# A change to a kernel

A Trainium2 kernel in raw Bass. Each change is traced through the code before it is run; then its result is given, and at the end why.

## The inputs

From the reference program:

~~~python
D_MODEL = 1024
BATCH = 1
SEQ = 512
DEPTH = 2
N_MIXERS = 2
ALPHA = (2 * DEPTH) ** 0.25
BETA = (8 * DEPTH) ** -0.25
LN_EPS = 1e-5
N_A = (DEPTH + 1) // 2
N_B = DEPTH // 2
D_FF = 2816
ML_HEADS = 4
ML_DQK = D_MODEL // (2 * ML_HEADS)
ML_DV = D_MODEL // ML_HEADS
ML_QK = ML_HEADS * ML_DQK
ML_PROJ = 2 * ML_QK + 2 * D_MODEL + 4 * ML_HEADS
CHUNK = 64
HEAD_DIM = 64
N_Q_HEADS = D_MODEL // HEAD_DIM
N_KV_HEADS = 4
GROUP = N_Q_HEADS // N_KV_HEADS
WINDOW = 128
BLOCK = 128
AT_PROJ = (N_Q_HEADS + 2 * N_KV_HEADS) * HEAD_DIM
MASK_VALUE = -1e30
HG_HEADS = 4
HG_DIM = 128
HG_WIDTH = HG_HEADS * HG_DIM
HG_CHUNK = 64
NSA_HEADS = 8
NSA_KV_HEADS = 2
NSA_GROUP = NSA_HEADS // NSA_KV_HEADS
NSA_DIM = 64
NSA_WIDTH = NSA_HEADS * NSA_DIM
NSA_KV_WIDTH = NSA_KV_HEADS * NSA_DIM
CMP_LEN = 32
CMP_STRIDE = 16
CMP_HIDDEN = 256
SLC_LEN = 64
SLC_TOP = 16
SLC_QBLOCK = 32
WINDOW_2 = 512
SWA_QBLOCK = 128
N_BRANCH = 3
MIX_WIDTH = HG_WIDTH + NSA_WIDTH
ROPE_THETA = 10000.0
def setup_inputs(seed=0):
    out = dict(first_inputs(seed))
    for name, value in second_inputs(seed + 1).items():
        if name != "x":
            out[name + "_2"] = value
    return out
def setup_inputs(seed=0):
    import zlib
    import numpy as np
    out = dict(_drawn_inputs(seed))
    spreads = {}
    factors = {'ml_norm_g': 8.0,
     'at_sink': 8.0,
     'hg_lb_logits_2': 8.0,
     'q_gain_2': 7.082,
     'k_gain_2': 7.718,
     'cmp_pe_k_2': 7.852}
    for name, (base, spread) in spreads.items():
        noise = np.random.default_rng([zlib.crc32(name.encode()), seed]).standard_normal(out[name].shape)
        drawn = base * np.exp(spread * noise) if base else spread * noise
        out[name] = __import__('jax').numpy.asarray(drawn.astype(out[name].dtype))
    for name, factor in factors.items():
        out[name] = (out[name] * factor).astype(out[name].dtype)
    return out
~~~

## The kernel

This version passes the check below. Parts that the changes do not touch are left out, as marked.

~~~python
from contextlib import ExitStack
import numpy as np
import concourse.bass as bass
from concourse import mybir
P = 128
T = 512
D = 1024
KD = D // P
FF = 2816
KF = FF // P
ALPHA = 4 ** 0.25
LN_EPS = 1e-5
RMS_EPS = 1e-6
NEG = -1e30
UT = 8
NRAW = 4
NW = 4
# ... lines 18 to 23 stand in the diff
PRE = 6
POST = 14
PAIRS = (POST - PRE) // 2
OUT_ORDER = (1, 5, 2, 6, 3, 7, 4)
HAND = ("A11", "S1", "A12", "S2", "S4", "S3", "A22")
REST = {"S1": 5, "S2": 6, "S4": 7}
QUARTER = {"A11": (0, 0), "A12": (1, 0), "S3": (0, 1), "A22": (1, 1)}
PRODUCTS = {1: ("A11", "B11", 0, True), 2: ("A12", "B21", 0, False), 3: ("S4", "B22", 2, False), 4: ("A22", "T4", 1, False),
            5: ("S1", "T1", 2, True), 6: ("S2", "T2", 1, False), 7: ("S3", "T3", 1, False)}
FORM_AT = {"A11": (0, 0), "A12": (0, 1), "S1": (1, 0), "S2": (1, 1), "S4": (2, 0), "A22": (2, 1), "S3": (3, None)}
ALU = mybir.AluOpType
ACT = mybir.ActivationFunctionType
AX = mybir.AxisListType.X
F32 = mybir.dt.float32
F32R = mybir.dt.float32r
U32 = mybir.dt.uint32
ADD, SUB, MULT, MAX, MIN = ALU.add, ALU.subtract, ALU.mult, ALU.max, ALU.min
EXP, SQUARE, SQRT, COPY, IDENT, SILU, SIGM, LN, ABS, TANH = (
    ACT.Exp, ACT.Square, ACT.Sqrt, ACT.Copy, ACT.Identity, ACT.Silu, ACT.Sigmoid, ACT.Ln, ACT.Abs, ACT.Tanh)
# ... lines 43 to 45 left out
V_SINK = 16
# ... lines 47 to 83 left out
    at, spans = 0, {}
# ... lines 85 to 89 left out
class Tally:
# ... lines 91 to 97 left out
    def up(self, name, *key, by=1):
        self.n[name] = self.n.get(name, 0) + by
        self.value[name, key] = self.n[name]
        return self.sem(name), by
    def also(self, name, *key):
        self.value[name, key] = self.n[name]
    def at(self, name, *key):
        return self.sem(name), self.value[name, key] if self.known else 1
# ... lines 106 to 112 left out
def f32(ap):
    return ap.bitcast(F32)
# ... lines 115 to 124 left out
class Chip:
    def __init__(self, nc, ctx, xin, xtin, wst, vec, row, tab, mats_in, gain, out):
        self.nc, self.xin, self.xtin, self.wst, self.vec, self.row, self.tab = nc, xin, xtin, wst, vec, row, tab
        self.mats_in, self.gain, self.out = mats_in, gain, out
        self.tally = Tally(lambda name: ctx.enter_context(nc.semaphore(name)))
        self.up, self.at, self.also = self.tally.up, self.tally.at, self.tally.also
        sb = self.sb = lambda name, shape, dt=F32, scope=ctx: scope.enter_context(nc.sbuf_tensor(name, shape, dt))
        self.ps = ctx.enter_context(nc.psum_tensor("ps", [P, 8, 512], F32))
        self.raw = [sb(f"raw{i}", [P, UT * P]) for i in range(NRAW)]
        self.whi = [sb(f"whi{i}", [P, UT * P], F32R) for i in range(NW)]
        self.wlo = [sb(f"wlo{i}", [P, UT * P], F32R) for i in range(NW)]
        self.xr = sb("xr", [P, 4, D])
        sb("pad0", [P, 48])
        self.xx = sb("xx", [P, 2 * KD * T], F32R)
        self.xh, self.xl = [self.xx[:, i * KD * T:(i + 1) * KD * T].rearrange("p (k t) -> p k t", t=T) for i in range(2)]
# ... lines 140 to 143 left out
        self.tmps = sb("tmp", [P, 5, T])
        self.tmp = [self.tmps[:, i, :] for i in range(5)]
# ... lines 146 to 148 left out
        self.source, self.sevens, self.freed, self.read, self.aside = [], [], {}, {}, {}
    def begin(self):
        self.tally.n = {}
        self.nhi = self.nlo = 0
    def bank(self, i):
        return self.ps[:, i, :]
    def col(self, c, n=1):
        return self.vc[:, c:c + n]
    def tabs(self, first, last=None):
        return self.tab[:, SPANS[first][0]:sum(SPANS[last or first])]
    def slot(self, u):
        return (u + 2 * FIRST7 * sum(u >= v for v in self.sevens)) % NW
    def hi(self, a, upto):
        while self.nhi <= min(upto, len(self.source) - 1):
            u = self.nhi
            self.one_hi(a, u)
            self.nhi += 1
    def one_hi(self, a, u):
        a.wait_ge(*self.at(f"raw{u % NRAW}", u))
        if u >= NW:
            a.wait_ge(*self.at(*self.freed.get(u, ("gemm", "unit", u - NW))))
        a.activation(self.whi[self.slot(u)][:, :], self.raw[u % NRAW][:, :], COPY).then_inc(*self.up("whi", u))
    def lo(self, v, upto):
        while self.nlo <= min(upto, len(self.source) - 1):
            u = self.nlo
            self.one_lo(v, u)
            self.nlo += 1
    def one_lo(self, v, u):
        v.wait_ge(*self.at("whi", u))
        v.tensor_tensor(self.wlo[self.slot(u)][:, :], self.raw[u % NRAW][:, :], f32(self.whi[self.slot(u)][:, :]), SUB).then_inc(*self.up("wlo", u))
    def fetch(self, s, u):
        into = self.raw[u % NRAW][:, :]
        if u in self.aside:
            into, event = self.aside[u]
            s.wait_ge(*self.at(*event))
        elif u >= NRAW:
            s.wait_ge(*self.at(*self.read.get(u - NRAW, ("wlo", u - NRAW))))
        s.dma_start(into, self.wst[self.source[u], :, :]).then_inc(*self.up(f"raw{u % NRAW}", u, by=16))
    def stored(self, h, i):
        return self.rows[:, i // 2, T * (i % 2):T * (i % 2) + T] if h else self.tmp[i]
    def w(self, u, j, n=1):
        return self.whi[self.slot(u)][:, j * P:(j + n) * P], self.wlo[self.slot(u)][:, j * P:(j + n) * P]
# ... lines 191 to 195 left out
    def halves(self, t, out, u, j, k, first, last):
        for b in range(2):
            sl = slice(b * HT, b * HT + HT)
            ins = self.three(t, out[:, sl], u, j, self.xh[:, k, sl], self.xl[:, k, sl], first and b == 0, last and b == 1)
        return ins
    def wide(self, t, out, u, k, i):
        sl = slice(i * P, i * P + P)
        wh, wl = self.w(u + k // 2, 4 * (k % 2), 4)
        t.matmul(out, self.xh[:, k, sl], wh, start=k == 0, stop=False)
        t.matmul(out, self.xh[:, k, sl], wl, start=False, stop=False)
        return t.matmul(out, self.xl[:, k, sl], wh, start=False, stop=k == KD - 1)
    def project(self, t, u, b, ks):
        if 0 in ks:
            t.wait_ge(*self.at("wlo", u))
        for k in ks:
            ins = self.halves(t, self.bank(b), u, k, k, k == 0, k == KD - 1)
            if k == KD - 1:
                ins.then_inc(*self.up("gemm", "unit", u))
# ... lines 214 to 254 stand in the diff
    def __init__(self, c, n, kind, by, first, row=None, then=None):
        self.c, self.n, self.kind, self.by, self.row, self.then = c, n, kind, by, row, then
        self.banks = (first, 4 - first)
    def start(self, u0, k):
        self.u0, self.k = u0, k
        self.end = u0 + k
        return self
    def bank(self, h, i):
        return self.c.bank(self.banks[h] + i)
    def turned(self, i, h):
        return self.c.bank(self.banks[0] + (2 * (i % 2) + h if self.kind else i))
    def source(self, i, h):
        z = self.c.z[i % 2] if self.kind == "rms" else self.c.xr[:, i, :]
        return z[:, 4 * P * h:4 * P * h + 4 * P]
# ... lines 269 to 274 left out
    def rows_s(self, s, done):
# ... lines 276 to 280 left out
        for j in range({"ln": 2, "rms": 1, None: 0}[self.kind]):
            r = self.row + 6 * j
            s.dma_start(c.rows[:, j, :], c.row[r:r + 1, :].broadcast_to([P, D])).then_inc(*c.up("rows", n, by=16))
    def tile_t(self, t, h, k, i, act):
# ... lines 285 to 291 left out
        ins = t.matmul(b, xl[:, sl], wh, start=False, stop=k == self.k - 1)
        if k == self.k - 1:
            ins.then_inc(*c.up("gemm", "out", self.n, h, i))
        elif k % 2 and i == 3:
            ins.then_inc(*c.up("gemm", "unit", u))
        if k % 2 and i == 3:
            c.also("gemm", "unit", u)
    def tensor(self, t, act, ready, between=None):
        c, K = self.c, self.k
        for h in range(2):
            whole = K if h == 0 else K - 2 * LAST
            for k in range(whole):
                if k % 2 == 0:
                    t.wait_ge(*c.at("wlo", self.unit(h, k)))
# ... lines 306 to 314 left out
        for i in range(4):
            for k in range(K - 2 * LAST, K):
                if i == 0 and k % 2 == 0:
                    t.wait_ge(*c.at("wlo", self.unit(1, k)))
# ... lines 319 to 328 left out
    def turn_t(self, t, i, h):
# ... lines 330 to 344 left out
        b, x = self.turned(i, h), self.source(i, h)
# ... lines 346 to 351 left out
    def lead_t(self, t, u0, banks):
        c, n = self.c, self.n
        for i in range(2):
            sl = slice(2 * i * P, 2 * i * P + 2 * P)
            t.wait_ge(*c.at("xl", n + 1, 2 * i + 1, 1))
            for m in range(4):
                if i == 0:
                    t.wait_ge(*c.at("wlo", u0 + m))
                for k in range(KD):
                    ins = c.three(t, banks[m][:, sl], u0 + m, k, c.xh[:, k, sl], c.xl[:, k, sl], k == 0, k == KD - 1)
                if i:
                    ins.then_inc(*c.up("gemm", "unit", u0 + m))
# ... lines 364 to 366 left out
    def lead_wide_t(self, t, u0, banks):
        c, n = self.c, self.n
        for part in range(2):
            t.wait_ge(*c.at("xl", n + 1, 2 * part + 1, 1))
            for k in range(KD):
                if part == 0 and k % 2 == 0:
                    t.wait_ge(*c.at("wlo", u0 + k // 2))
                for i in (2 * part, 2 * part + 1):
                    ins = c.wide(t, banks[i], u0, k, i)
                if part and k % 2:
                    ins.then_inc(*c.up("gemm", "unit", u0 + k // 2))
# ... lines 378 to 380 left out
    def add_v(self, v, h, i):
        c, n = self.c, self.n
        x, st = c.xr[:, i, 4 * P * h:4 * P * h + 4 * P], c.st[:, i, :]
        v.wait_ge(*c.at("gemm", "out", n, h, i))
        if n == 0 and h == i == 0:
            v.wait_ge(*c.at("xrin"))
        v.scalar_tensor_tensor(out=x, in0=self.bank(h, i), scalar=self.by, in1=x, op0=MULT, op1=ADD).then_inc(*c.up("res", n, h, i))
# ... lines 388 to 496 left out
    def square_a(self, a, h, i):
# ... lines 498 to 504 left out
        a.activation(c.tmp[4], x, SQUARE, accum_out=st[:, 2 * h:2 * h + 1]).then_inc(*c.up("nsq", n, h, i))
    def root_a(self, a, i):
# ... lines 507 to 515 left out
        a.activation(st[:, 14:15], st[:, 13:14], SQRT, bias=c.col(V_EPS)).then_inc(*c.up("nsd", n, i))
    def again_a(self, a, i):
        c, n = self.c, self.n
        x, st = c.xr[:, i, :], c.st[:, i, :]
        for h in range(2):
# ... lines 521 to 523 left out
            a.activation(c.tmp[4], x[:, 4 * P * h:4 * P * h + 4 * P], SQUARE, accum_out=st[:, 16 + h:17 + h]).then_inc(*c.up("nsq", n, h, i))
        a.wait_ge(*c.at("nsq", n, 1, i))
        a.activation(st[:, 18:19], st[:, 16:17], IDENT, bias=c.col(V_EPS + 1), scale=1.0 / D).then_inc(*c.up("nsq", n, "mean", i))
# ... lines 527 to 614 left out
class Ffn:
    units = 2 * KF + KF + 2
    def __init__(self, c, s, u0, before, nm, hf, hr, tz, zf, es, fb):
        self.c, self.s, self.u0, self.before = c, s, u0, before
# ... lines 619 to 638 left out
    def bank(self, j, i):
        if j >= 2:
            return self.c.bank(4 + (2 * j + i) % 4)
        return self.c.bank(2 * j + i + (self.before.banks[1] if self.before else 0))
# ... lines 643 to 650 left out
        at = HK * (j % 2 if half is None else half)
# ... lines 652 to 663 left out
    def raw(self, j, i):
        return self.c.raw[(self.u0 + 2 * j + i) % NRAW]
    def sources(self, row):
        out = row + 2 * KF
        piece = [[out + h * KF // 2 + (PRE + PAIRS * kh) // 2 + b for b in range(2)] for kh, h in ((0, 0), (0, 1), (1, 0), (1, 1))]
# ... lines 669 to 674 left out
    def hh(self, k):
        slot = k if k < PRE else (k - POST + PRE if k < POST + 4 else k - POST - 4)
# ... lines 677 to 746 left out
    def rows_t(self, t, h, k, i, first=False, last=False, event=None):
# ... lines 748 to 753 left out
        ins = t.matmul(b, hl[:, sl], wh, start=False, stop=last, skip_group_check=added)
        if event:
            ins.then_inc(*c.up("gemm", *event))
    def out_half_t(self, t, n, f, b, p):
# ... lines 758 to 767 left out
        if b:
            self.c.also("prod", self.s, "made", n, p)
# ... lines 770 to 792 left out
    def out_t(self, t):
        c, s, nm = self.c, self.s, self.nm
        n = nm.n
        for h in range(2):
            for k in range(PRE):
                u = self.unit_of(h, k)
                if k % 2 == 0:
                    t.wait_ge(*c.at("wlo", u))
# ... lines 801 to 811 left out
                if last:
                    c.also("gemm", "unit", u)
        self.seven_out_t(t)
        for k in range(POST, KF):
            u, last = self.unit_of(0, k), k == KF - 1
            if k % 2 == 0:
                t.wait_ge(*c.at("wlo", u))
# ... lines 819 to 821 left out
            if last:
                c.also("gemm", "unit", u)
        for i in range(4):
            if i % 2 == 0:
                t.wait_ge(*c.at("g2", s, "out", i // 2))
            for k in range(POST, KF):
                u, last = self.unit_of(1, k), k == KF - 1
                if i == 0 and k % 2 == 0:
                    t.wait_ge(*c.at("wlo", u))
# ... lines 831 to 838 left out
                        nm.turn_t(t, i - 1, 1)
                if (i, k) == (1, KF - 2) and not nm.kind:
                    nm.turn_t(t, 0, 1)
                self.rows_t(t, 1, k, i, False, last, ("out", n, 1, i) if last else ("unit", u) if k % 2 and i == 3 else None)
                if last and i == 3:
                    c.also("gemm", "unit", u)
        if not nm.kind:
            nm.turn_t(t, 3, 1)
    def tensor(self, t):
        c, s, u0 = self.c, self.s, self.u0
        for j in range(FIRST7):
            u = u0 + 2 * j
            if j < 2 and self.before:
                if j == 0:
# ... lines 853 to 864 stand in the diff
                    if k == 0:
                        t.wait_ge(*c.at("wlo", u + i))
                        if j >= 2:
                            t.wait_ge(*(c.at("gated", s, j - 2) if i else c.at("silu", s, j - 2)))
                    ins = c.halves(t, self.bank(j, i), u + i, k, k, k == 0, k == KD - 1)
                    if k == KD - 1:
                        ins.then_inc(*c.up("gemm", "unit", u + i))
        for j in range(FIRST7, KF):
            self.seven_t(t, j)
        self.out_t(t)
    def high_a(self, a, j, r):
        c, s = self.c, self.s
        if j == FIRST7 or r == 3 and j == FIRST7 + 1:
            a.wait_ge(*c.at("gemm", "unit", self.u0 + 2 * FIRST7 - NW + r))
        else:
            a.wait_ge(*c.at("prod", s, j - 2 if r == 3 else j - 1, (2, 6, 4, 7)[r]))
        whi = c.whi[self.tile(r)]
        if r == 0:
            u = self.u0 + 2 * j
            a.wait_ge(*c.at(f"raw{u % NRAW}", u))
            out, x = whi[:, :], self.raw(j, 0)[:, :]
        elif r == 1:
            a.wait_ge(*c.at("sum", s, j, 2))
            out, x = whi[:, :], self.es[:, 0:2, :].rearrange("p a n -> p (a n)")
        elif r == 2:
            a.wait_ge(*c.at("fbin", s, j))
            a.wait_ge(*c.at("sum", s, j, 4))
            out, x = whi[:, :], self.fb[:, :]
# ... lines 893 to 900 left out
    def silu_a(self, a, j):
        c, s = self.c, self.s
        if j < FIRST7:
            a.wait_ge(*c.at("gemm", "unit", self.u0 + 2 * j))
# ... lines 905 to 908 left out
        a.activation(c.tmp[2 + j % 2], self.bank(j, 0) if j < FIRST7 else self.both(j, 0), SILU).then_inc(*c.up("silu", s, j))
    def split_a(self, a, *ks):
        c, s = self.c, self.s
        for k in ks:
# ... lines 913 to 916 left out
            else:
                a.wait_ge(*c.at("gemm", "part", self.nm.n, 1, 3))
            a.wait_ge(*c.at("gated", s, k))
            a.activation(self.hh(k), self.hf[:, k, :], COPY).then_inc(*c.up("hh", s, k))
    def split_v(self, v, *ks):
        c, s = self.c, self.s
        for k in ks:
            v.wait_ge(*c.at("hh", s, k))
            v.tensor_tensor(self.hl(k), self.hf[:, k, :], f32(self.hh(k)), SUB).then_inc(*c.up("hl", s, k))
# ... lines 926 to 930 left out
    def hand_sum_v(self, v, name):
# ... lines 932 to 943 left out
        else:
            v.wait_ge(*c.at("sum", s, "hand", "S2"))
            ins = v.scalar_tensor_tensor(out=out, in0=self.hand_raw("S2"), scalar=-1.0, in1=a12, op0=MULT, op1=SUB)
        ins.then_inc(*c.up("sum", s, "hand", name))
    def hand_low_v(self, v, *names):
        c, s = self.c, self.s
        for name in names:
# ... lines 951 to 953 left out
            v.tensor_tensor(lo, self.hand_raw(name), f32(hi), SUB).then_inc(*c.up("flo", s, "hand", name))
    def out_sum_v(self, v, n, b):
# ... lines 956 to 958 left out
        if n == 1:
            for event in (("flo", s, KF - 1, 1), ("sum", s, KF - 1, 4)) if b else (("flo", s, KF - 1, 2),):
                v.wait_ge(*c.at(*event))
            for i in (u, u + 2):
                v.wait_ge(*c.at(f"raw{i % NRAW}", i))
            ins = v.tensor_tensor(x, w12, w11, SUB)
        elif n == 2:
            v.wait_ge(*c.at("flo", s, "out", 2 + b))
            v.wait_ge(*c.at(f"raw{(u + 6) % NRAW}", u + 6))
            ins = v.tensor_tensor(x, w22, x, SUB)
        elif n == 3:
            v.wait_ge(*c.at(f"raw{(u + 8) % NRAW}", u + 8))
            ins = v.tensor_tensor(x, x, w22, SUB)
        else:
            v.wait_ge(*c.at("sum", s, "out", 2, b))
            v.wait_ge(*c.at("flo", s, "out", 4 + b))
            ins = v.tensor_tensor(w21, w21, x, SUB)
        ins.then_inc(*c.up("sum", s, "out", n, b))
    def out_hi_a(self, a, *fs):
        c, s = self.c, self.s
        for f in fs:
            g, b = f // 2, f % 2
            a.wait_ge(*(c.at("gemm", "unit", self.s0 - NW + f) if f < NW else c.at("prod", s, "used", OUT_ORDER[(f - NW) // 2], b)))
            if g in (1, 3, 5, 6):
                a.wait_ge(*c.at("sum", s, "out", {1: 1, 3: 2, 5: 3, 6: 4}[g], b))
            else:
                u = self.s0 + {0: 0, 2: 4, 4: 6}[g] + b
                a.wait_ge(*c.at(f"raw{u % NRAW}", u))
            a.activation(self.out_form(f)[0][:, :], self.out_from(f), COPY).then_inc(*c.up("fhi", s, "out", f))
    def out_lo_v(self, v, *fs):
        c, s = self.c, self.s
        for f in fs:
            hi, lo = self.out_form(f)
            v.wait_ge(*c.at("fhi", s, "out", f))
            v.tensor_tensor(lo[:, :], self.out_from(f), f32(hi[:, :]), SUB).then_inc(*c.up("flo", s, "out", f))
    def part_v(self, v, h, i):
        c, nm = self.c, self.nm
        v.wait_ge(*c.at("gemm", "part", nm.n, h, i))
# ... lines 997 to 999 left out
        v.scalar_tensor_tensor(out=x, in0=nm.bank(h, i), scalar=nm.by, in1=x, op0=MULT, op1=ADD).then_inc(*c.up("part", nm.n, h, i))
    def out_seed_a(self, a, p):
        c, s = self.c, self.s
        a.wait_ge(*c.at("prod", s, "made", 1, p))
        a.wait_ge(*c.at("part", self.nm.n, 0, 2 * p + 1))
        a.activation(self.abe(p, 1), self.abe(p, 0), COPY, scale=-1.0).then_inc(*c.up("seed", s, "out", p))
    def out_e5_a(self, a, p):
        c, s = self.c, self.s
        a.wait_ge(*c.at("prod", s, "made", 5, p))
        a.wait_ge(*c.at("gated", s, KF - 2 + p))
        a.activation(c.tmp[2 + p], self.abe(p, 2), COPY).then_inc(*c.up("e5", s, "out", p))
    def out_u2c_a(self, a, p):
        c, s = self.c, self.s
        a.wait_ge(*c.at("prod", s, "made", 6, p))
        a.wait_ge(*c.at("g2", s, KF - 2 + p))
        a.wait_ge(*c.at("u2", s, KF - 2 + p))
        a.activation(c.tmp[p], self.abe(p, 1), COPY).then_inc(*c.up("u2c", s, "out", p))
    def out_g2_v(self, v, p):
        c, s = self.c, self.s
        v.wait_ge(*c.at("prod", s, "made", 3, p))
        v.wait_ge(*c.at("u2c", s, "out", p))
        v.scalar_tensor_tensor(out=self.abe(p, 2), in0=c.tmp[p], scalar=-1.0, in1=self.abe(p, 2), op0=MULT, op1=SUB).then_inc(
            *c.up("g2", s, "out", p))
    def out_u2_v(self, v, p):
        c, s = self.c, self.s
        v.wait_ge(*c.at("prod", s, "made", 7, p))
        v.wait_ge(*c.at("e5", s, "out", p))
        v.wait_ge(*c.at("part", self.nm.n, 1, 2 * p + 1))
        v.tensor_tensor(self.abe(p, 3), self.abe(p, 1), c.tmp[2 + p], ADD).then_inc(*c.up("u2", s, "out", p))
# ... lines 1029 to 1060 left out
        c.nhi = self.s0 + 10
# ... lines 1062 to 1112 left out
        c.nlo = self.s0 + 10
# ... lines 1114 to 1121 left out
    def scalar(self, a):
# ... lines 1123 to 1134 left out
        for j in range(FIRST7, KF):
# ... lines 1136 to 1148 left out
            a.activation(c.tmp[j % 2][:, HT:T], self.acc(j, 2), COPY).then_inc(*c.up("e5", s, j))
# ... lines 1150 to 1154 left out
            a.activation(c.tmp[j % 2][:, 0:HT], self.acc(j, 1), COPY).then_inc(*c.up("u2c", s, j))
# ... lines 1156 to 1164 left out
    def low_v(self, v, j, r):
        c, s = self.c, self.s
        hi, lo = c.whi[self.tile(r)], c.wlo[self.tile(r)]
# ... lines 1168 to 1176 left out
        v.tensor_tensor(lo, x, f32(hi), SUB).then_inc(*c.up("flo", s, j, r))
    def sum_v(self, v, j, n):
# ... lines 1179 to 1181 left out
        if n == 1:
            if j > FIRST7:
                v.wait_ge(*c.at("flo", s, j - 1, 1))
            v.wait_ge(*c.at(f"raw{(u + 1) % NRAW}", u + 1))
            ins = v.tensor_tensor(s1, w1, w2, ADD)
        elif n == 2:
# ... lines 1188 to 1190 left out
            v.wait_ge(*c.at(f"raw{u % NRAW}", u))
# ... lines 1192 to 1202 left out
    def gate_v(self, v, j):
        c, s = self.c, self.s
        v.wait_ge(*c.at("silu", s, j))
        if j < FIRST7:
            v.wait_ge(*c.at("gemm", "unit", self.u0 + 2 * j + 1))
        else:
            v.wait_ge(*c.at("prod", s, j, 4))
        v.tensor_tensor(self.hf[:, j, :], c.tmp[2 + j % 2], self.bank(j, 1) if j < FIRST7 else self.both(j, 1), MULT).then_inc(*c.up("gated", s, j))
    def u2_v(self, v, j):
# ... lines 1212 to 1214 left out
        v.tensor_tensor(self.acc(j, 1, 1), self.acc(j, 1), c.tmp[j % 2][:, HT:T], ADD).then_inc(*c.up("u2", s, j))
    def g2_v(self, v, j):
# ... lines 1217 to 1219 left out
        v.scalar_tensor_tensor(out=self.acc(j, 0, 1), in0=c.tmp[j % 2][:, 0:HT], scalar=-1.0, in1=self.acc(j, 2), op0=MULT,
                               op1=SUB).then_inc(*c.up("g2", s, j))
# ... lines 1222 to 1224 left out
    def t_v(self, v, q, out, x, y):
        c, s = self.c, self.s
        v.tensor_tensor(self.scratch(out), self.scratch(x), self.scratch(y), SUB).then_inc(*c.up("tsum", s, q))
    def tl_v(self, v, q):
        c, s = self.c, self.s
        hi, lo = self.moving(f"T{q}")
        v.wait_ge(*c.at("th", s, q))
        v.tensor_tensor(lo, self.scratch({1: 1, 2: 4, 3: 0, 4: 3}[q]), f32(hi), SUB).then_inc(*c.up("tl", s, q))
    def vector(self, v):
        c, s, u0 = self.c, self.s, self.u0
        c.lo(v, u0 + 3)
        v.wait_ge(*(c.at("xl", self.before.n + 1, 3, 1) if self.before else c.at("xl", "first", KD - 1)))
# ... lines 1237 to 1299 left out
    def more(self, s, unit):
# ... lines 1301 to 1305 left out
        s.dma_start(self.fb[:, HK:2 * HK], self.c.wst[self.c.source[self.u0 + 2 * j + 1], :, HK:2 * HK]).then_inc(*self.c.up("fbin", self.s, j, by=16))
# ... lines 1307 to 1322 left out
class Mlstm:
# ... lines 1324 to 1327 left out
        self.c, self.u0, self.before = c, u0, before
# ... lines 1329 to 1338 left out
        self.att, self.em = sb("at", [P, 256]), sb("em", [P, 256])
# ... lines 1340 to 1344 left out
        self.unit, self.first, u, chunk = {}, {}, u0, 0
# ... lines 1346 to 1355 left out
        self.slot = {name: p for p, name in enumerate(self.slots)}
# ... lines 1357 to 1375 left out
        for h, at in enumerate((50, 70, 93)):
# ... lines 1377 to 1390 left out
    def tensor(self, t):
        c = self.c
        up, at = c.up, c.at
        for kind, *a in self.steps:
            if kind == "mm":
# ... lines 1396 to 1406 left out
                if q % 4 == 0:
                    t.wait_ge(*at("wlo", u + q // 4))
# ... lines 1409 to 1419 left out
                if q % 4 == 3:
                    ins.then_inc(*up("gemm", "unit", u + q // 4))
# ... lines 1422 to 1427 left out
            elif kind == "S":
                h, i = a
                if i == 0:
                    for x in "qk":
                        t.wait_ge(*at("mev", self.slot[f"{x}{h}"]))
# ... lines 1433 to 1437 left out
            elif kind == "PV":
                h, j = a
                p, b = self.p[h % 2], 4 + 2 * (j % 2)
                if j == 0:
                    t.wait_ge(*at("mp", h, 3))
                    t.wait_ge(*at("mev", self.slot[f"v{h}"], 1))
# ... lines 1444 to 1471 left out
    def scalar(self, a_):
        c, a = self.c, a_
        up, at = c.up, c.at
        g, f, e1, e2 = c.tmp[0:4]
        for kind, *x in self.steps:
# ... lines 1477 to 1480 left out
            elif kind == "evac":
                p, = x
                name, u = self.slots[p], self.unit[p]
                if self.two(p):
                    h = int(name[1])
                    for i in range(2):
                        b = c.bank(self.banks[p][i]).rearrange("p (a n) -> p a n", n=256)
                        a.wait_ge(*(at("gemm", "unit", u + 1) if i else at("mhalf", p)))
# ... lines 1489 to 1495 left out
                a.wait_ge(*at("gemm", "unit", u))
                if name == "g":
                    a.activation(g, b, IDENT, bias=c.col(V_GB)).then_inc(*up("mev", p))
# ... lines 1499 to 1539 left out
            elif kind == "rs":
                h, = x
                a.wait_ge(*at("mmv", h, 3))
                a.activation(self.sd[:, h % 2, :, :], self.mv[:, h % 2, :, 1:2], SQRT, bias=c.col(V_EPS + 2), scale=4.0).then_inc(*up("msd", h))
            elif kind == "store":
                k, = x
                a.wait_ge(*at("mhT", k))
                a.activation(c.xh[:, k, :], c.bank(4 + k % 4), COPY, scale=c.col(V_MNG + k)).then_inc(*up("xh", "m", k))
    def vector(self, v):
        c = self.c
        up, at = c.up, c.at
        g, f, e1, e2 = c.tmp[0:4]
        for kind, *x in self.steps:
# ... lines 1553 to 1565 left out
            elif kind == "gD":
                v.wait_ge(*at("mg", "ln"))
                v.memset(e2[0:64, :], 1.0).then_inc(*up("mf", "ones"))
                v.scalar_tensor_tensor(out=f[0:64, :], in0=f[0:64, :], scalar=0.0, in1=e1[0:64, :], op0=MIN, op1=SUB).then_inc(*up("mf", "logf"))
# ... lines 1570 to 1573 left out
                v.tensor_tensor(self.fx, g[0:64, :], e1[0:64, :], SUB).then_inc(*up("mf", "fx"))
# ... lines 1575 to 1580 left out
                v.tensor_tensor(self.nm, self.nM, e1[0:64, :], SUB).then_inc(*up("mrows"))
# ... lines 1582 to 1615 left out
            elif kind == "gt":
                h, = x
                for j in range(4):
                    og = self.og[:, j, h, :]
                    v.wait_ge(*at("mev", self.slot[f"o{h}"], j // 2))
                    v.wait_ge(*at("mhn", h, j))
                    v.scalar_tensor_tensor(out=og, in0=og, scalar=1.0, in1=self.hh[h % 2][:, j, :], op0=ADD, op1=MULT).then_inc(*up("mgt", h, j))
            elif kind == "store":
                k, = x
                v.wait_ge(*at("xh", "m", k))
                v.scalar_tensor_tensor(out=c.xl[:, k, :], in0=c.bank(4 + k % 4), scalar=c.col(V_MNG + k), in1=f32(c.xh[:, k, :]),
                                       op0=MULT, op1=SUB).then_inc(*up("xl", "m", k))
    def gpsimd(self, g):
        c = self.c
        up, at = c.up, c.at
        for kind, *x in self.steps:
# ... lines 1632 to 1639 left out
            elif kind == "hn":
                h, = x
                g.wait_ge(*at("mrs", h))
                for j in range(4):
                    hh = self.hh[h % 2][:, j, :]
                    g.tensor_scalar(hh, hh, self.mv[:, h % 2, j, 0:1], self.sd[:, h % 2, j, :], SUB, MULT).then_inc(*up("mhn", h, j))
    def tables(self, s, after):
        c = self.c
        s.wait_ge(*c.at(*after))
        s.dma_start(self.tb[:, :], c.tabs("mle", "mge")).then_inc(*c.up("mtb", by=16))
    def more(self, s, unit):
        c = self.c
        for h, n in enumerate((10, 11, 15, 19)):
            if unit != self.u0 + n:
                continue
            if h == 0:
                s.wait_ge(*c.at("mrows"))
                s.dma_start(self.bounds, self.nM).then_inc(*c.up("mbounds", by=16))
# ... lines 1658 to 1660 left out
            for d in range(2):
                row = self.bounds[32 * d + h:32 * d + h + 1, :]
                s.dma_start(self.nb[h % 2][d][:, :], row.broadcast_to([P, T])).then_inc(*c.up(f"mbc{h % 2}", h, by=16))
class Window:
# ... lines 1665 to 1676 left out
        self.c, self.u0, self.before = c, u0, before
# ... lines 1678 to 1688 left out
        self.nsink = sb("ns", [P, 16])
        self.top, self.sums, self.es = (sb(x, [P, 2, 4, 2]) for x in ("nm", "su", "es"))
        self.unit, self.first, u, chunk = {}, {}, u0, 0
# ... lines 1692 to 1700 left out
    def bank(self, p):
        return p if p < 4 else p % 2
    def order(self):
        slot = {name: p for p, name in enumerate(self.slots)}
# ... lines 1705 to 1732 left out
    def step_t(self, t, kind, *a):
        c = self.c
        up, at = c.up, c.at
        if kind == "mm":
# ... lines 1737 to 1750 left out
            if q % 4 == 0:
                t.wait_ge(*at("wlo", u + q // 4))
            wh, wl = c.w(u + q // 4, 2 * (q % 4), 2)
            for i in range(4):
# ... lines 1755 to 1758 left out
                ins = t.matmul(o, c.xl[:, q, sl], wh, start=False, stop=q == KD - 1 and i % 2 == 1)
                if q == KD - 1 and i == 1:
                    ins.then_inc(*up("whalf"))
            if q % 4 == 3:
                ins.then_inc(*up("gemm", "unit", u + q // 4))
# ... lines 1764 to 1814 left out
    def scalar(self, a):
        c = self.c
        up, at = c.up, c.at
        for kind, *y in self.all():
# ... lines 1819 to 1822 left out
            elif kind == "evac":
                p, = y
                name, u = self.slots[p], self.unit[p]
                if name == "v":
                    for i in range(2):
                        a.wait_ge(*(at("gemm", "unit", u + 1) if i else at("whalf")))
                        a.activation(self.vt[:, 2 * i:2 * i + 2, :], c.bank(i).rearrange("p (a n) -> p a n", n=256), COPY).then_inc(*up("wev", p, i))
                    continue
                a.wait_ge(*at("gemm", "unit", u))
# ... lines 1832 to 1859 left out
            elif kind == "rt":
# ... lines 1861 to 1864 left out
                a.activation(c.tmp[x % 2], c.bank(self.held(x)[1]), COPY).then_inc(*up("wrr", x))
# ... lines 1866 to 1869 left out
            elif kind == "ahead":
                c.hi(a, self.u0 + y[0])
    def vector(self, v):
        c = self.c
        up, at = c.up, c.at
        begun = []
        for kind, *y in self.all():
            if kind in ("mm", "S"):
                while begun:
                    self.low_v(v, begun.pop(0))
            if kind == "evac" and self.slots[y[0]] != "v":
                begun.append(y[0])
            if kind == "mm":
                u = self.unit_begins(*y)
                if u is not None:
# ... lines 1885 to 1898 stand in the diff
                        v.wait_ge(*at("wex", x - 2))
                v.wait_ge(*at("wqk", m))
                for g in range(2):
                    if m >= 2:
                        v.wait_ge(*at("wexp", m - 2, g))
                    v.tensor_tensor_reduce(out=self.sx[m % 2][:, g, 0:w], in0=c.bank(4 + g)[:, 0:w], in1=self.bias[:, 2 * (x % 2) + g, d0:d0 + w], scale=-1.0,
                                           scalar=self.nsink[:, 2 * x + g:2 * x + g + 1], op0=ADD, op1=MIN,
                                           accum_out=self.top[:, x % 2, i, g:g + 1]).then_inc(*up("wmax", m, g))
            elif kind == "es":
                x, = y
                v.wait_ge(*at("wmax", 4 * x + 3, 1))
                if x >= 2:
                    v.wait_ge(*at("winv", x - 2, "sum"))
                v.tensor_tensor(self.es[:, x % 2, :, :], self.top[:, x % 2, :, :], over(c.col(V_SINK + 2 * x, 2), 4), ADD).then_inc(*up("wes", x))
# ... lines 1913 to 1920 left out
            elif kind == "o":
# ... lines 1922 to 1924 left out
                v.tensor_tensor(self.res[:, x, :], c.bank(self.held(x)[0]), c.tmp[x % 2], MULT).then_inc(*up("wo", x))
            elif kind == "store":
                x, = y
                v.wait_ge(*at("xh", "w", x))
                v.tensor_tensor(c.xl[:, x, :], self.res[:, x, :], f32(c.xh[:, x, :]), SUB).then_inc(*up("xl", "w", x))
            elif kind == "ahead":
                c.lo(v, self.u0 + y[0])
    def low_v(self, v, p):
        c, name = self.c, self.slots[p]
        v.wait_ge(*c.at("wev", p))
        if name[0] == "k":
            ins = v.tensor_tensor(self.kl[:, p, :], c.bank(self.bank(p)), f32(self.k[:, p, :]), SUB)
        else:
            x = int(name[1])
            ins = v.scalar_tensor_tensor(out=self.ql[:, x, :], in0=c.bank(self.bank(p)), scalar=0.125, in1=f32(self.q[:, x, :]), op0=MULT, op1=SUB)
# ... lines 1940 to 1942 left out
        up, at = c.up, c.at
# ... lines 1944 to 1963 left out
    def more(self, s, unit):
        pass
    def tables(self, s, after):
        c = self.c
        s.wait_ge(*c.at(*after))
        s.dma_start(self.dist[:, :], c.tabs("dist")).then_inc(*c.up("wtb", by=16))
# ... lines 1970 to 1976 left out
class Nsa:
# ... lines 1978 to 2004 left out
    units = 35 + KD
    halves = (0, 1, 2, 4, 8, 16, 32, 64)
    decay_at = {1: 0, 2: 512, 4: 768, 8: 896, 16: 960, 32: 992, 64: 1008, 128: 1016}
    def __init__(self, c, l, u0, before, after, scope):
        self.c, self.l, self.u0, self.before, self.after = c, l, u0, before, after
        early = ExitStack()
# ... lines 2011 to 2029 left out
        self.trig, self.gain = sb("ntr", [P, 2, 4, 64], F32, early), sb("nga", [P, 2, 4, 64], F32, early)
        self.ctrig = sb("nct", [64, 2, 64], F32, early)
        self.rq, self.rk, self.rc = sb("nrq", [P, 2, 4, 64], F32, early), sb("nrk", [P, 2, 4, 2, 64], F32, early), sb("nrc", [64, 2, 64], F32, early)
        early.close()
# ... lines 2034 to 2036 left out
        self.slot = {name: p for p, name in enumerate(self.slots)}
        self.steps = self.order()
        self.unit, u = {}, u0
# ... lines 2040 to 2055 left out
        at = {}
# ... lines 2057 to 2105 left out
    def tables(self, s, after):
        c, l = self.c, self.l
        s.wait_ge(*c.at(*after))
        s.dma_start(self.gain[:, :, :, :], c.gain[l].rearrange("p (a b n) -> p a b n", a=2, b=4)).then_inc(*c.up("ngain", l, by=16))
        s.dma_start(self.trig[:, :, :, :], c.tabs("cost", "sint").rearrange("p (a b n) -> p a b n", a=2, b=4)).then_inc(*c.up("ngain", l, by=16))
        s.dma_start(self.ctrig[:, :, :], c.tabs("cosc", "sinc")[0:64, :].rearrange("p (a n) -> p a n", a=2)).then_inc(*c.up("ngain", l, by=16))
        s.dma_start(self.mats[:, :, :], c.mats_in[l].rearrange("c p n -> p c n")).then_inc(*c.up("nmats", l, by=16))
        s.dma_start(self.htb[:, :], c.tabs("near")).then_inc(*c.up("nhtb", l, by=16))
        s.dma_start(self.tb[:, :], c.tabs("seen", "cone")).then_inc(*c.up("ntb", l, by=16))
# ... lines 2115 to 2132 left out
        for b, before in self.banks.get(("hz", h), ()):
# ... lines 2134 to 2146 left out
    def tensor(self, t):
        c, l = self.c, self.l
        up, at = c.up, c.at
        for step in self.steps:
# ... lines 2151 to 2156 left out
            if kind == "mm":
# ... lines 2158 to 2162 left out
                elif name == "Q":
                    if q % 4 == 0:
                        t.wait_ge(*at("wlo", u))
                    for i in (2 * (q % 2), 2 * (q % 2) + 1):
                        ins = self.quarter_t(t, c.bank(banks[i]), u, q, i)
                    if q % 4 == 3:
                        ins.then_inc(*up("gemm", "unit", u))
                elif len(banks) == 2:
                    if q % 4 == 0:
                        t.wait_ge(*at("wlo", u))
# ... lines 2173 to 2184 left out
                    if q % 4 == 3:
                        ins.then_inc(*up("gemm", "unit", u))
                elif name[0] == "H":
                    if q == 0:
                        t.wait_ge(*at("nxx", l, int(name[1])))
                    t.wait_ge(*at("wlo", u))
# ... lines 2191 to 2196 left out
                    ins.then_inc(*up("gemm", "unit", u))
# ... lines 2198 to 2206 left out
            elif kind == "h1":
                ch, = a
                t.wait_ge(*at("nevd", l, self.slot[f"H{ch}"]))
# ... lines 2210 to 2223 left out
            elif kind == "turn":
                t.wait_ge(*at("nev", l, self.slot["gt"]))
# ... lines 2226 to 2228 left out
            elif kind == "lv":
                h, m = a
                half, b = self.halves[m], c.bank(self.ring[step])
                if m == 0:
                    t.wait_ge(*at("nevd", l, self.slot[f"hq{h}"]))
# ... lines 2234 to 2256 left out
            elif kind == "val":
# ... lines 2258 to 2260 left out
                for i in range(2):
                    t.wait_ge(*at("nbk", l, h, i))
                    t.wait_ge(*at("nevd" if i else "nev", l, self.slot["HIa" if h < 2 else "HIb"], i))
# ... lines 2264 to 2322 left out
    def scalar(self, a):
        c, l = self.c, self.l
        up, at = c.up, c.at
# ... lines 2326 to 2328 left out
        for step in self.steps:
# ... lines 2330 to 2336 left out
            elif kind == "evac":
# ... lines 2338 to 2342 left out
                if name[:2] in ("HI", "HG"):
# ... lines 2344 to 2350 left out
                    for i in range(2):
                        if i:
                            a.wait_ge(*at("gemm", "unit", last))
                        a.activation(self.kq[h % 2][:, T * i:T * i + T], c.bank(self.banks_of[name][i]), SILU).then_inc(*up("nev", l, p, i))
                    continue
                a.wait_ge(*at("gemm", "unit", last))
# ... lines 2357 to 2371 left out
            elif kind == "hs":
# ... lines 2373 to 2375 left out
                a.wait_ge(*at("gemm", "unit", self.final(name)))
# ... lines 2377 to 2380 left out
                a.activation(c.tmp[(0, 4)[i % 2]][:, 0:n], b[:, 0:n], SQUARE).then_inc(*up("nsq", l, name, i))
# ... lines 2382 to 2397 left out
            elif kind == "cmp":
                ch, = x
                a.wait_ge(*at("nxa", l, ch))
                if ch:
                    a.wait_ge(*at("gemm", "unit", self.final("H0")))
# ... lines 2403 to 2427 left out
            elif kind == "val":
# ... lines 2429 to 2437 left out
                a.activation(c.tmp[4], b, SQUARE).then_inc(*up("hsq", l, h))
# ... lines 2439 to 2472 left out
            elif kind == "cp":
# ... lines 2474 to 2476 left out
                a.activation(c.tmp[2], c.bank(7), COPY).then_inc(*up("ncc", l, i))
            elif kind == "rt":
# ... lines 2479 to 2481 left out
                a.activation(c.tmp[3], c.bank(7), COPY).then_inc(*up("nrr", l, n))
            elif kind == "store":
                k, = x
                if k == 0:
                    a.wait_ge(*at("gemm", "unit", self.final("HGb")))
# ... lines 2487 to 2493 left out
    def vector(self, v):
        c, l = self.c, self.l
        up, at = c.up, c.at
# ... lines 2497 to 2501 left out
        v.tensor_tensor(cs[2], l1, cs[0], SUB).then_inc(*up("nlb", l, "d"))
# ... lines 2503 to 2518 left out
        v.tensor_tensor(cs[6], cs[4 + l], cs[4], SUB).then_inc(*up("nlb", l, "lb"))
# ... lines 2520 to 2523 left out
        for step in self.steps:
# ... lines 2525 to 2549 left out
            elif kind == "evac" and self.slots[x[0]][:2] == "HI":
                p, = x
                half = 2 * P * (self.slots[p][2] == "b")
                v.wait_ge(*at("gemm", "unit", self.final(self.slots[p])))
# ... lines 2554 to 2592 left out
            elif kind == "val":
                h, = x
                v.wait_ge(*at("hsq", l, h))
                v.tensor_reduce(self.ss[:, 4 * h:4 * h + 4], blocks(c.tmp[4]), AX, ADD).then_inc(*up("nss", l, h))
# ... lines 2597 to 2617 left out
            elif kind == "ca":
                ch, = x
                v.wait_ge(*at("nmats", l))
                v.wait_ge(*at("nev", l, self.slot["ckcv"[2 * ch:2 * ch + 2]]))
# ... lines 2622 to 2632 left out
            elif kind == "cmp":
                ch, = x
                v.wait_ge(*at("nxh", l, ch))
                v.tensor_tensor(self.xxl[:, :, :], self.xx, f32(self.xxh[:, :, :]), SUB).then_inc(*up("nxx", l, ch))
# ... lines 2637 to 2657 left out
            elif kind == "o":
# ... lines 2659 to 2663 left out
                v.tensor_tensor(c.tmp[n % 2], c.bank(4), c.tmp[3], MULT).then_inc(*up("no", l, n))
# ... lines 2665 to 2682 left out
    def level(self, v, h, m):
        c, l = self.c, self.l
        up, at = c.up, c.at
# ... lines 2686 to 2691 left out
        else:
            o = self.decay_at[half]
            both = kq[:, 0:2 * (T + half)].rearrange("p (a n) -> p a n", a=2)[:, :, 0:T].rearrange("p a (j r) -> p a j r", r=2 * half)[:, :, :, 0:half]
            by = d[:, o:o + T // half].rearrange("p (j a) -> p a j", a=2)[:, ::-1, :][:, :, :, None].broadcast_to([P, 2, T // (2 * half), half])
# ... lines 2696 to 2698 left out
            v.tensor_tensor(both, both, by, MULT).then_inc(*up("nup", l, h, m))
# ... lines 2700 to 2733 left out
        up, at = c.up, c.at
# ... lines 2735 to 2755 left out
        lo, hi = slice(0, 32), slice(32, 64)
# ... lines 2757 to 2763 left out
        up, at = c.up, c.at
# ... lines 2765 to 2791 left out
        up, at = c.up, c.at
# ... lines 2793 to 2832 left out
        u, n, ffns, nm, rows, tables, after = 0, 0, 0, None, {}, {}, None
# ... lines 2834 to 3004 left out
    for q, at in enumerate((0, 64, 32, 96)):
# ... lines 3006 to 3052 left out
~~~

## The check

Each version is built for the chip and then run in the instruction-level simulator with its race detector on. The run must end, and the outputs must be finite and agree with the reference within bounds. A version can fail by a data race, a semaphore race, a deadlock, NaN or inf, wrong values, a read of memory that it has not written, or a refusal by the build. The simulator fills memory that was never written with NaN and refuses most reads of bytes that still belong to an earlier tile. The race detector takes semaphore waits and drains, with what follows from them, as order. Queue order serves between TensorE's matmuls and transposes, except in the row-tile case below; on another engine it does not order a compute instruction's write after an earlier compute instruction's read, whatever the distance. It also counts as data races, when nothing orders them, two engines on one PSUM bank and 32-partition quadrant, reads included; two matmuls from different row tiles of one tiling mode into one bank and quadrant; and two Pool instructions in which different Q7 cores both read or both write the same 16 partitions, the cores being counted from each operand's start partition. A wait on an engine's compute instruction covers its earlier compute instructions. Most reads of SBUF or PSUM bytes last written under another tensor's name are refused, padding included.

## Change 1, to the kernel above

~~~diff
--- before.py
+++ after.py
@@ -18,6 +18,7 @@
 AHEAD = 2
 LAST = 4
 FIRST7 = 3
+WARM = 5
 HT = T // 2
 LINE = 16
 HK = KD // 2 * P
@@ -214,41 +215,61 @@
 class Start:
     def __init__(self, c):
         self.c, self.xt = c, c.xr[:, :, :].rearrange("p i (a t) -> p (i a) t", t=T)
+    def piece(self, tile, h):
+        return tile[:, T * h:T * h + T]
     def sync(self, s):
         c = self.c
         xs = c.xtin.rearrange("(k p) t -> p k t", p=P)
-        c.fetch(s, 0)
-        for i in range(4):
-            if i == 3:
-                c.fetch(s, 1)
-            s.dma_start(self.xt[:, 2 * i:2 * i + 2, :], xs[:, 2 * i:2 * i + 2, :]).then_inc(*c.up(f"xin{i}", by=16))
+        for h in range(2):
+            for u in range(2):
+                s.dma_start(self.piece(c.raw[u], h), self.piece(c.wst[c.source[u], :, :], h)).then_inc(*(c.up(f"raw{u}", u, by=16) if h else c.up(f"early{u}", by=16)))
+            for i in (2 * h, 2 * h + 1):
+                s.dma_start(self.xt[:, 2 * i:2 * i + 2, :], xs[:, 2 * i:2 * i + 2, :]).then_inc(*c.up(f"xin{i}", by=16))
         c.fetch(s, 2)
         s.dma_start(c.vc[:, :], c.vec).then_inc(*c.up("vcin", by=16))
         c.fetch(s, 3)
         s.dma_start(c.res[:, :], c.tabs("ident")).then_inc(*c.up("resin", by=16))
         s.wait_ge(*c.at("xl", "first", KD - 1))
         s.dma_start(c.xr[:, :, :], c.xin.rearrange("(i p) d -> p i d", p=P)).then_inc(*c.up("xrin", by=16))
+    def half_a(self, a, h):
+        c = self.c
+        for u in range(2):
+            key = (u,) if h else (u, 0)
+            a.wait_ge(*(c.at(f"raw{u}", u) if h else c.at(f"early{u}")))
+            a.activation(self.piece(c.whi[c.slot(u)], h), self.piece(c.raw[u], h), COPY).then_inc(*c.up("whi", *key))
+    def half_v(self, v, h):
+        c = self.c
+        for u in range(2):
+            key, hi = (u,) if h else (u, 0), self.piece(c.whi[c.slot(u)], h)
+            v.wait_ge(*c.at("whi", *key))
+            v.tensor_tensor(self.piece(c.wlo[c.slot(u)], h), self.piece(c.raw[u], h), f32(hi), SUB).then_inc(*c.up("wlo", *key))
     def scalar(self, a):
         c = self.c
-        c.hi(a, 0)
+        self.half_a(a, 0)
         for k in range(KD):
+            if k == 4:
+                self.half_a(a, 1)
             if k % 2 == 0:
                 a.wait_ge(*c.at(f"xin{k // 2}"))
             a.activation(c.xh[:, k, :], self.xt[:, k, :], COPY).then_inc(*c.up("xh", "first", k))
-            if k == 5:
-                c.hi(a, 1)
+        c.nhi = 2
         a.wait_ge(*c.at("vcin"))
     def vector(self, v):
         c = self.c
-        c.lo(v, 0)
+        v.memset(c.tmp[2], 0.0).then_inc(*c.up("made", "zero"))
+        self.half_v(v, 0)
         for k in range(KD):
+            if k == 4:
+                self.half_v(v, 1)
             v.wait_ge(*c.at("xh", "first", k))
             v.tensor_tensor(c.xl[:, k, :], self.xt[:, k, :], f32(c.xh[:, k, :]), SUB).then_inc(*c.up("xl", "first", k))
-            if k == 5:
-                c.lo(v, 1)
+        c.nlo = 2
         v.wait_ge(*c.at("vcin"))
     def tensor(self, t):
-        pass
+        c, zero = self.c, self.c.tmp[2][:, 0:HT]
+        t.wait_ge(*c.at("made", "zero"))
+        for i in range(WARM):
+            t.matmul(c.bank(7)[:, 0:HT], zero[:, 0:P], zero, start=True, stop=True)
     def gpsimd(self, g):
         g.wait_ge(*self.c.at("vcin"))
 class Norm:
@@ -853,12 +874,14 @@
                     self.before.lead_t(t, u, [self.bank(m // 2, m % 2) for m in range(4)])
                 continue
             if j == 0:
-                for i in range(2):
-                    t.wait_ge(*c.at("wlo", u + i))
-                    for k in range(KD):
+                for k in range(KD):
+                    for i in range(2):
+                        if k % 4 == 0:
+                            t.wait_ge(*c.at("wlo", *((u + i,) if k else (u + i, 0))))
                         t.wait_ge(*c.at("xl", "first", k))
                         ins = c.halves(t, self.bank(j, i), u + i, k, k, k == 0, k == KD - 1)
-                    ins.then_inc(*c.up("gemm", "unit", u + i))
+                        if k == KD - 1:
+                            ins.then_inc(*c.up("gemm", "unit", u + i))
                 continue
             for k in range(KD):
                 for i in range(2):
@@ -1885,14 +1908,14 @@
                     c.lo(v, u + AHEAD)
                 if y == [3, 0]:
                     v.wait_ge(*at("wtb"))
-                    v.tensor_scalar(self.nsink[:, :], c.col(V_SINK, 16), -1.0, 1.0, MULT, MULT).then_inc(*up("wns"))
+                    v.tensor_scalar(self.nsink[:, :], c.col(V_SINK, 16), -1.0, 1.0, MULT, MULT).then_inc(*up("made", "sinks"))
             elif kind == "S":
                 m, = y
                 x, i = divmod(m, 4)
                 j0, j1 = self.near(i)
                 w, d0 = (j1 - j0 + 1) * P, (j0 - i + 1) * P
                 if m == 0:
-                    v.wait_ge(*at("wns"))
+                    v.wait_ge(*at("made", "sinks"))
                 if i == 0:
                     v.wait_ge(*at("wbias", x))
                     if x >= 2:
~~~

### Trace

1. The hunks in order.
 - Constants: `WARM = 5` is added.
 - `Start`:
   - `piece` takes 512 of the 1024 columns of a weight tile.
   - `sync` splits the loads of units 0 and 1 into two DMAs each, with new semaphores `early0` and `early1`.
   - `half_a` and `half_v` split by half, and `nhi`/`nlo` are set to 2.
   - `vector` zeroes `tmp[2]` and bumps the new semaphore `made`.
   - `tensor` runs five matmuls into bank 7, columns 0:256.
 - `Ffn.tensor`, j = 0: the loops over i and k change places, with `wlo` waits at k = 0 and k = 4.
 - `Window.vector`: `wns` becomes `made` with key `"sinks"`.

2. Loads. With h = 0, `sync` issues columns 0:512 of units 0 and 1 on `early0` and `early1`, then `xin0` and `xin1`. With h = 1 it issues columns 512:1024 on `raw0` and `raw1`, then `xin2` and `xin3`. `raw` tiles are `[P, 1024]`, and 512·1 + 512 = 1024, so the slices fit on both sides.
 Could one semaphore reach 16 from a mix of the two halves? Each half has its own name, and each gets exactly one DMA of 16 here. The Trainium skill's DMA page says that only the full 16 means all data landed, and advises one semaphore per in-flight slot; the two halves keep to both. `raw0` still stands at 16 for unit 0, so the value recorded for unit 4 stays 32, as in the passing code.

3. ScalarE. `half_a(a, 0)` waits for `early0 >= 16` and writes `whi` slot 0, columns 0:512, making `whi` 1 with key (0, 0). Unit 1 makes 2 with key (1, 0). Then come xh 0..3. At k = 4, `half_a(a, 1)` waits for `raw0 >= 16` and `raw1 >= 16`, giving `whi` 3 with key (0,) and 4 with key (1,). Then come xh 4..7.
 `c.nhi = 2` equals what the old loop left, so the next `hi` gives unit 2 the value 5. The keys asked for, `c.at("whi", u)`, have the form (u,), which matches. Only the printed ScalarE paths raise `whi`, in issue order.

4. VectorE. `half_v(v, 0)` waits for `whi` 1 and 2 and raises `wlo` to 1 and 2. After xl 0..3, `half_v(v, 1)` waits for 3 and 4 and raises `wlo` to 3 and 4. The raw columns it reads were seen landed by ScalarE before that `whi` increment, so the order follows through it.
 Can VectorE and ScalarE wait on each other here? ScalarE waits only on DMAs in `Start`, and those DMAs wait on nothing until `xl` of k = 7. VectorE waits on ScalarE in the same sequence in which ScalarE produces: whi 1, whi 2, xh 0..3, whi 3, whi 4, xh 4..7. There is no cycle.

5. Reuse of `raw`. `fetch(4)` waits for `wlo` with key 0, which is now 3, the second half of unit 0. That increment follows VectorE's first-half read, and VectorE had waited for `whi` 3, which covers ScalarE's earlier reads of both halves. Unit 5 waits for `wlo` 4. Neither refill can overtake a reader.
 `xr` is refilled after `xl` of k = 7, which follows all reads of `xt`.

6. Ffn, j = 0, u = 0.
 - At k = 0, i = 0 the wait is `wlo` key (0, 0) = 1; at i = 1 it is key (1, 0) = 2. `xl` of k = 0 follows.
 - `halves` gets j = k, so `w` reads columns 128k to 128k + 128. For k = 0..3 this ends at 512, inside the first half.
 - At k = 2 there is no `wlo` wait, and columns 256:384 are covered by the first pair.
 - At k = 4 the waits are keys (0,) = 3 and (1,) = 4, and columns 512:640 are second-half bytes.
 - At k = 7 the columns are 896:1024.
 The written and read halves agree.

7. PSUM under the interleave. `bank(0, 0)` is 0 and `bank(0, 1)` is 1. Can the start of one group clear the other? The Trainium skill's PSUM page says that the clearing covers the bank holding the output and the quadrants written, so groups in banks 0 and 1 do not touch. Within one bank only the first 256-column half starts, and the other half overwrites onto cleared bits, as the `first and b == 0` argument shows.
 At k = 7 the increments come for unit 0 and then unit 1, the same sequence as before. ScalarE may read bank 0 while TensorE finishes bank 1, which is a different bank.

8. Warm matmuls. The operands are fp32 `tmp[2][:, 0:128]` as stationary and `[:, 0:256]` as moving, with an fp32 output of 256 columns, half a bank. Shapes are 128 by 128 and 128 by 256, which are within limits.
 `v.memset(c.tmp[2], 0.0)` writes all 512 columns under the name `tmp`, and TensorE waits for `made >= 1`. No NaN fill can be read.

9. Who next touches `tmp[2]`? `silu_a` with j = 0 writes `c.tmp[2 + j % 2]`, after `gemm` of unit 0. That increment is issued on TensorE after the five matmuls, and a wait on an engine's compute instruction covers its earlier compute instructions. So both the read by TensorE and the memset before it are ordered ahead of the write. Closed by `a.wait_ge(*c.at("gemm", "unit", self.u0 + 2 * j))`.

10. Who next touches bank 7? j = 1 uses banks 2 and 3, and j = 2 gives 4 + (4 + i) % 4 = 4 and 5. The next users are the output rows in `out_t`, at `nm.bank(0, 3)` = 7, whose matmul lines are partly left out. The evacuations and seeds printed wait on `prod` or `gemm`, raised by TensorE after these matmuls.
 Do the warm bits matter? They mark columns 0:256 as written; each warm matmul both starts and stops its group. `PRODUCTS` marks products 1 and 5 True, which looks like the opening flag, but the line using it is not printed. Nothing printed shows dependence on a clean bank 7.

11. `made`. VectorE raises it to 1 in `Start` and to 2 with the `"sinks"` key in `Window`. Could the wait for 1 be met by another increment? Both come from the same in-order engine, the zero first. The VectorE wait for `"sinks"` asks for 2, so the earlier 1 cannot release it. The other printed `"made"` strings are keys under `prod`, not this semaphore. Net semaphore growth is two (`early0`, `early1`, `made` in; `wns` out), and the total cannot be formed from the printed lines.

12. Forecast. No fault was found in the counts, the halves or the ordering. The riskiest new access is the TensorE read of `tmp[2]` against the later SiLU write, and the `gemm` unit wait closes it. The unprinted bank 7 matmuls and the semaphore total leave a small remainder. The version is expected to pass.

Verdict before the run: it passes the check (chance of passing: 88 in 100).

### Result

The version passed the check. It also gave the right result on a Trainium2 chip.

## Why change 1 passed

A near version failed with a semaphore race:

~~~text
SemaphoreRace: Activation (I-34732) waits for semaphore $186 s_raw0 >= 16, which can be met by SP (I-52) (incremented it to 16) and also by SP (I-57) (incremented it to 32): on hardware the wait may pass after either.
~~~

From that version to this one (the hunks that bear on the fault; 5 others are left out):

~~~diff
--- before.py
+++ after.py
@@ -223,8 +223,7 @@
         for h in range(2):
             for u in range(2):
-                s.dma_start(self.piece(c.raw[u], h), self.piece(c.wst[c.source[u], :, :], h)).then_inc(*c.up(f"raw{u}", *((u,) if h else (u, 0)), by=16))
-            for k in ((0, 1, 2) if h == 0 else (4, 6)):
-                n = 1 if k < 2 else 2
-                s.dma_start(self.xt[:, k:k + n, :], xs[:, k:k + n, :]).then_inc(*c.up(f"xin{k}", by=16))
+                s.dma_start(self.piece(c.raw[u], h), self.piece(c.wst[c.source[u], :, :], h)).then_inc(*(c.up(f"raw{u}", u, by=16) if h else c.up(f"early{u}", by=16)))
+            for i in (2 * h, 2 * h + 1):
+                s.dma_start(self.xt[:, 2 * i:2 * i + 2, :], xs[:, 2 * i:2 * i + 2, :]).then_inc(*c.up(f"xin{i}", by=16))
         c.fetch(s, 2)
         s.dma_start(c.vc[:, :], c.vec).then_inc(*c.up("vcin", by=16))
@@ -237,5 +236,5 @@
         for u in range(2):
             key = (u,) if h else (u, 0)
-            a.wait_ge(*c.at(f"raw{u}", *key))
+            a.wait_ge(*(c.at(f"raw{u}", u) if h else c.at(f"early{u}")))
             a.activation(self.piece(c.whi[c.slot(u)], h), self.piece(c.raw[u], h), COPY).then_inc(*c.up("whi", *key))
     def half_v(self, v, h):
~~~

The change could most easily have broken where one weight tile is now loaded by two DMAs. Each half increments its own semaphore: `.then_inc(*(c.up(f"raw{u}", u, by=16) if h else c.up(f"early{u}", by=16)))`. ScalarE follows with `a.wait_ge(*(c.at(f"raw{u}", u) if h else c.at(f"early{u}")))`. So within `Start` the only increment that can take `early0` to 16 is the first half's, and the only one that can take `raw0` to 16 is the second half's.

In the near version both halves incremented `raw{u}`, with keys `(u, 0)` and `(u,)`, and nothing ordered the second DMA's increment after a wait on the first or after the first's increment. The message names this: the wait for `s_raw0 >= 16` can be met by SP (I-52), which took it to 16, and by SP (I-57), which took it to 32. These are the two halves of unit 0, the first two increments of `raw0` that `sync` issues.

The rule comes from the message, and the Trainium skill's DMA page gives the hardware reason: a DMA's engines finish independently, so increments from two DMAs in flight can together fill the count before the first has fully landed.

The interleaved matmuls hold because the `wlo` waits at `k % 4 == 0` match the column halves, and units 0 and 1 use separate banks.

The trace in hindsight. The forecast was right. Step 2 decided it: each half has its own semaphore, with one DMA of 16 on each.

Step 11's "Net semaphore growth is two (`early0`, `early1`, `made` in; `wns` out)" holds, since three come in and one goes out;

Step 10 rested on left-out lines for the later matmuls in bank 7 and on the flag column of `PRODUCTS`, read as looking like the opening flag. Step 11 left the semaphore total open. The pass settles both for the check: the build found room for the semaphores, and no bank 7 conflict or wrong value appeared. The reported chip run also gave the right result.

To carry over. When one DMA load is split into two that are in flight together, check that each increment a wait did not count is ordered after that wait or after the increments it counted, or goes to another semaphore, as here.
